# A change to a kernel

A Trainium2 kernel in Tile. Each change is traced through the code before it is run; then its result is given, and at the end why.

## The inputs

From the reference program:

~~~python
D_MODEL = 1024
BATCH = 1
SEQ = 256
DEPTH = 2
ATTN_HEADS = 8
ATTN_HEAD_DIM = 128
ATTN_WIDTH = ATTN_HEADS * ATTN_HEAD_DIM
MOBA_BLOCK = 256
MOBA_TOPK = 3
MOBA_QUERY_BLOCK = 32
SSM_HEADS = 16
SSM_HEAD_DIM = 64
SSM_WIDTH = SSM_HEADS * SSM_HEAD_DIM
SSM_GROUPS = 2
SSM_STATE = 128
SSM_CONV = 4
SSM_CHUNK = 128
SSM_CONV_CH = SSM_WIDTH + 2 * SSM_GROUPS * SSM_STATE
SGU_GROUPS = 8
SGU_GROUP_DIM = 128
SGU_WIDTH = SGU_GROUPS * SGU_GROUP_DIM
SGU_CHUNK = 128
N_BRANCHES = 3
FFN_HIDDEN = 2816
NORM_EPS = 1e-6
IN_SIZES = (ATTN_WIDTH, ATTN_WIDTH, ATTN_WIDTH, SSM_WIDTH, SSM_CONV_CH, SSM_HEADS,
            SGU_WIDTH, SGU_WIDTH, N_BRANCHES * D_MODEL)
IN_COLS = sum(IN_SIZES)
kernel_name = "hybrid_moba_ssd_gmlp_macaron_block"
F32 = jnp.float32
_drawn_inputs = setup_inputs
def setup_inputs(seed: int = 0) -> dict:
    key = jax.random.key(seed)
    ks = jax.random.split(key, 32)
    L = DEPTH
    def nrm(k, shape, scale):
        return jax.random.normal(k, shape, F32) * scale
    def gain(k, shape):
        return 1.0 + 0.05 * jax.random.normal(k, shape, F32)
    dt0 = jnp.exp(jax.random.uniform(ks[9], (L, SSM_HEADS), F32)
                  * (jnp.log(0.1) - jnp.log(0.001)) + jnp.log(0.001))
    return {
        "x": jax.random.normal(ks[0], (BATCH, SEQ, D_MODEL), F32),
        "ffn1_pre_g": gain(ks[1], (L, D_MODEL)),
        "ffn1_w_gu": nrm(ks[2], (L, D_MODEL, 2 * FFN_HIDDEN), D_MODEL ** -0.5),
        "ffn1_w_down": nrm(ks[3], (L, FFN_HIDDEN, D_MODEL), FFN_HIDDEN ** -0.5),
        "ffn1_post_g": gain(ks[4], (L, D_MODEL)),
        "mix_pre_g": gain(ks[5], (L, D_MODEL)),
        "w_in": nrm(ks[6], (L, D_MODEL, IN_COLS), D_MODEL ** -0.5),
        "conv_w": nrm(ks[7], (L, SSM_CONV, SSM_CONV_CH), SSM_CONV ** -0.5),
        "conv_b": nrm(ks[8], (L, SSM_CONV_CH), 0.02),
        "dt_bias": dt0 + jnp.log(-jnp.expm1(-dt0)),
        "a_log": jnp.log(jax.random.uniform(ks[10], (L, SSM_HEADS), F32, 1.0, 16.0)),
        "d_skip": gain(ks[11], (L, SSM_HEADS)),
        "ssm_norm_g": gain(ks[12], (L, SSM_WIDTH)),
        "sgu_ln_g": gain(ks[13], (L, SGU_WIDTH)),
        "sgu_ln_b": nrm(ks[14], (L, SGU_WIDTH), 0.02),
        "sgu_w": nrm(ks[15], (L, SGU_GROUPS, SGU_CHUNK, SGU_CHUNK), SGU_CHUNK ** -0.5),
        "sgu_b": gain(ks[16], (L, SGU_GROUPS, SGU_CHUNK)),
        "p_attn": nrm(ks[17], (L, ATTN_WIDTH, D_MODEL), ATTN_WIDTH ** -0.5),
        "p_ssm": nrm(ks[18], (L, SSM_WIDTH, D_MODEL), SSM_WIDTH ** -0.5),
        "p_sgu": nrm(ks[19], (L, SGU_WIDTH, D_MODEL), SGU_WIDTH ** -0.5),
        "w_out": nrm(ks[20], (L, D_MODEL, D_MODEL), D_MODEL ** -0.5),
        "mix_post_g": gain(ks[21], (L, D_MODEL)),
        "ffn2_pre_g": gain(ks[22], (L, D_MODEL)),
        "ffn2_w_gu": nrm(ks[23], (L, D_MODEL, 2 * FFN_HIDDEN), D_MODEL ** -0.5),
        "ffn2_w_down": nrm(ks[24], (L, FFN_HIDDEN, D_MODEL), FFN_HIDDEN ** -0.5),
        "ffn2_post_g": gain(ks[25], (L, D_MODEL)),
    }
def setup_inputs(seed=0):
    import zlib
    import numpy as np
    out = dict(_drawn_inputs(seed))
    spreads = {}
    factors = {'conv_b': 2.718, 'sgu_ln_g': 3.265, 'sgu_ln_b': 8.0}
    for name, (base, spread) in spreads.items():
        noise = np.random.default_rng([zlib.crc32(name.encode()), seed]).standard_normal(out[name].shape)
        drawn = base * np.exp(spread * noise) if base else spread * noise
        out[name] = __import__('jax').numpy.asarray(drawn.astype(out[name].dtype))
    for name, factor in factors.items():
        out[name] = (out[name] * factor).astype(out[name].dtype)
    return out
~~~

## The kernel

This version passes the check below.

~~~python
from contextlib import ExitStack
import numpy as np
import concourse.bass as bass
import concourse.tile as tile
from concourse import mybir
from concourse._compat import with_exitstack
F32 = mybir.dt.float32
BF16 = mybir.dt.bfloat16
F32R = mybir.dt.float32r
AF = mybir.ActivationFunctionType
ALU = mybir.AluOpType
AX = mybir.AxisListType
P = 128
L = 2
S = 256
NT = S // P
D = 1024
KD = D // P
FF = 2816
KF = FF // P
NH = 8
HD = 128
SH = 16
SP = 64
SG = 2
CT = 12
EPS = 1e-6
NEG = -1e30
C_GELU = 0.7978845608028654
A_GELU = 0.044715
FCH = [512] * 5 + [256]
C_ID, C_TRI, C_MASK, C_D0, C_D1, C_N = 0, 128, 256, 384, 512, 768
G_F1, G_MX, G_F2, G_SSM, G_CW, G_CB, G_SB, G_N = 0, 8, 16, 24, 32, 80, 92, 100
RAW, SPLIT, HOLD, LEAD, NEAR = 4, 10, 6, 2, 3
B4, B2 = 19, 6
@with_exitstack
def trunk(ctx, tc, a):
    nc = tc.nc
    V, A, G, T = nc.vector, nc.scalar, nc.gpsimd, nc.tensor
    cst = ctx.enter_context(tc.tile_pool(name="cst", bufs=1))
    ring = ctx.enter_context(tc.tile_pool(name="ring", bufs=1))
    big = ctx.enter_context(tc.tile_pool(name="big", bufs=1))
    sm = ctx.enter_context(tc.tile_pool(name="sm", bufs=2))
    psum = ctx.enter_context(tc.tile_pool(name="psum", bufs=1, space=bass.MemoryType.PSUM))
    ctx.enter_context(tc.manual_schedule())
    def b4(name, shape=(P, 1024), dt=F32):
        return big.tile(list(shape), dt, name=name, tag="b4", bufs=B4)
    def b2(name, shape=(P, 512), dt=F32):
        return big.tile(list(shape), dt, name=name, tag="b2", bufs=B2)
    def acc(name):
        return psum.tile([P, 512], F32, name=name, tag="acc", bufs=6)
    def accs(name):
        slots = {}
        def dst(key, t):
            if (key, t) not in slots:
                slots[key, t] = acc(name)
            return slots[key, t]
        return slots, dst
    def tr(name):
        return psum.tile([P, 512], F32, name=name, tag="tr", bufs=2)
    def small(name, n, dt=F32, bufs=2):
        return sm.tile([P, n], dt, name=name, tag=name, bufs=bufs)
    con = cst.tile([P, C_N], F32, name="con")
    par = cst.tile([P, L, G_N], F32, name="par")
    h = [cst.tile([P, D], F32, name=f"h{t}") for t in range(NT)]
    nc.scalar.dma_start(con, a["con"])
    nc.scalar.dma_start(par, a["par"].rearrange("l p g -> p l g"))
    for t in range(NT):
        nc.sync.dma_start(h[t], a["x"][t * P:(t + 1) * P, :])
    ident, tri, mask = (con[:, o:o + P] for o in (C_ID, C_TRI, C_MASK))
    alibi = [con[:, C_D0:C_D1], con[:, C_D1:C_N]]
    hpar = cst.tile([P, L, 3, SH], F32, name="hpar")
    nc.gpsimd.dma_start(hpar, bass.AP(tensor=a["hpar"].tensor, offset=a["hpar"].offset,
                                      ap=[[0, P], [1, L * 3 * SH]]))
    ones = cst.tile([P, P], F32, name="ones")
    G.memset(ones, 1.0)
    nhalf = cst.tile([P, 1], F32, name="nhalf")
    G.memset(nhalf, -0.5)
    trir = cst.tile([P, P], F32R, name="trir")
    def row(name, l, width=D):
        t = b4(f"row_{name}{l}")
        src = a[name]
        nc.gpsimd.dma_start(t[:, :width], bass.AP(tensor=src.tensor, offset=src.offset + l * width,
                                                  ap=[[0, P], [1, width]]))
        return t
    tasks = []
    def spawn(g, wait=0):
        e = [g, wait, False]
        tasks.append(e)
        return e
    def step(e):
        try:
            e[1] = next(e[0]) or 0
        except StopIteration:
            e[2] = True
            tasks.remove(e)
    def tick():
        for e in list(tasks):
            if e[2]:
                continue
            if e[1] > 0:
                e[1] -= 1
            else:
                step(e)
    def finish(*es):
        for e in es:
            while not e[2]:
                step(e)
    blocks = []
    for l in range(L):
        for n in range(44):
            blocks.append(a["gu1"][l, n])
        for n in range(KF):
            blocks.append(a["dn1"][l, n])
        for n in range(84 + 32):
            blocks.append(a["mix"][l, n])
        for n in range(44):
            blocks.append(a["gu2"][l, n])
        for n in range(KF):
            blocks.append(a["dn2"][l, n])
    NB = len(blocks)
    raws, parts = {}, {}
    todo = []
    def load(i):
        if i < NB:
            raws[i] = ring.tile([P, 1024], F32, name="raw", tag="raw", bufs=RAW)
            nc.sync.dma_start(raws[i], blocks[i])
    def split(i):
        if i >= NB:
            return
        hi = ring.tile([P, 1024], F32R, name="whi", tag="whi", bufs=SPLIT)
        lo = ring.tile([P, 1024], F32R, name="wlo", tag="wlo", bufs=SPLIT)
        w = raws.pop(i)
        A.copy(hi, w)
        V.tensor_tensor(lo, w, hi.bitcast(F32), op=ALU.subtract)
        parts[i] = (hi, lo)
        load(i + RAW)
    def done(i):
        del parts[i]
        todo.append(i + SPLIT)
    def need(i):
        while i not in parts:
            split(todo.pop(0))
    lead = [0]
    chains = [0]
    def pump():
        tick()
        if todo and (chains[0] == 0 or todo[0] - lead[0] <= NEAR):
            split(todo.pop(0))
    pos = [0]
    def unit(i, t, items, xh, xl, dst):
        hi, lo = parts[i]
        for k, off, n, key, first, last in items:
            o = dst(key, t)[:, :n]
            T.matmul(o, xh(k, t), hi[:, off:off + n], start=first, stop=False)
            T.matmul(o, xh(k, t), lo[:, off:off + n], start=False, stop=False)
            T.matmul(o, xl(k, t), hi[:, off:off + n], start=False, stop=last)
    def gemm(items, xh, xl, dst, head=0, tail=0, on_done=None):
        n = len(items)
        i0 = pos[0]
        pos[0] += n
        order = [(j, t, items[j]) for j in range(head, n - tail) for t in range(NT)]
        def by_tile(lo, hi):
            keys = sorted({it[3] for j in range(lo, hi) for it in items[j]})
            out = []
            for t in range(NT):
                if t == 0:
                    out += [(j, t, [it for it in items[j] if it[3] == key]) for key in keys for j in range(lo, hi)]
                else:
                    out += [(j, t, items[j]) for j in range(lo, hi)]
            return [p for p in out if p[2]]
        order = by_tile(0, head) + order + by_tile(n - tail, n)
        final = {j: n_ for n_, (j, _, _) in enumerate(order)}
        for n_, (j, t, part) in enumerate(order):
            need(i0 + j)
            lead[0] = max(lead[0], i0 + j)
            unit(i0 + j, t, part, xh, xl, dst)
            if final[j] == n_:
                done(i0 + j)
            if on_done is not None:
                for it in part:
                    if it[5]:
                        on_done(it[3], t)
            pump()
    def chunk(key, kt=KD, n=512):
        per = 1024 // n
        return [[(b * per + j, j * n, n, key, b * per + j == 0, b * per + j == kt - 1) for j in range(per)]
                for b in range(kt // per)]
    def rsqrt(ss, name, scale, eps=EPS, coef=1.0):
        ss = list(ss)
        v = small(name + "v", 1)
        G.tensor_scalar(v, ss[0], scale / coef ** 2, eps / coef ** 2, op0=ALU.mult, op1=ALU.add)
        if len(ss) > 1:
            G.tensor_scalar(v, ss[1], scale / coef ** 2, v, op0=ALU.mult, op1=ALU.add)
        r = small(name, 1, bufs=4)
        G.tensor_tensor(r, v, nhalf, op=ALU.pow)
        return r
    def sumsq(src, name):
        ss = small(name, 1, bufs=6)
        junk = b2("junk", (P, src.shape[-1]), BF16)
        A.activation(junk, src, AF.Square, accum_out=ss)
        return ss
    def to_parts(src, hi, lo, gcol=None, scale=None):
        for q in range(2):
            ps = tr("xtr")
            for j in range(4):
                k = q * 4 + j
                T.transpose(ps[:, j * P:(j + 1) * P], src[:, k * P:(k + 1) * P], ident)
            if gcol is None:
                o_h, o_l = (x[:, q * 4:q * 4 + 4, :] for x in (hi, lo))
                p3 = ps.rearrange("p (k t) -> p k t", k=4)
                if scale is None:
                    A.copy(o_h, p3)
                    V.tensor_tensor(o_l, p3, o_h.bitcast(F32), op=ALU.subtract)
                else:
                    A.activation(o_h, p3, AF.Copy, scale=scale)
                    V.scalar_tensor_tensor(o_l, p3, scale, o_h.bitcast(F32), op0=ALU.mult, op1=ALU.subtract)
            else:
                o_h, o_l = (x[:, q * 4:q * 4 + 4, :] for x in (hi, lo))
                xg = b2("xg", (P, 4, P))
                V.tensor_tensor(xg, ps.rearrange("p (k t) -> p k t", k=4),
                                gcol[:, q * 4:q * 4 + 4, None].to_broadcast([P, 4, P]), op=ALU.mult)
                A.copy(o_h, xg)
                V.tensor_tensor(o_l, xg, o_h.bitcast(F32), op=ALU.subtract)
            yield 0
    class XT:
        def __init__(self, name):
            self.hi, self.lo = {}, {}
            self.name = name
        def new(self, t):
            self.hi[t] = b4(f"{self.name}h{t}", (P, KD, P), F32R)
            self.lo[t] = b4(f"{self.name}l{t}", (P, KD, P), F32R)
            return self.hi[t], self.lo[t]
        def h(self, k, t):
            return self.hi[t][:, k, :]
        def l(self, k, t):
            return self.lo[t][:, k, :]
    def pre(t, x, r2, gcol):
        yield from to_parts(h[t], *x.new(t), gcol=gcol)
        yield 1
        r2[t] = rsqrt([sumsq(h[t], "s2")], "r2", 1.0 / D)
    class After:
        def __init__(self, slots, nxt):
            self.slots, self.nxt, self.ready, self.tasks = slots, nxt, set(), {}
        def __call__(self, key, t):
            self.ready.add((key, t))
            if t not in self.tasks:
                self.tasks[t] = spawn(self.run(t, *self.nxt))
        def run(self, t, grow, coef, x, r2, gcol, out):
            ss, pg = [], []
            for q in range(2):
                while (q, t) not in self.ready:
                    yield 0
                ss.append(sumsq(self.slots[q, t], "s1"))
                g = b2("pg")
                V.tensor_tensor(g, self.slots[q, t], grow[:, q * 512:q * 512 + 512], op=ALU.mult)
                pg.append(g)
                if q == 1:
                    chains[0] += 1
            r = rsqrt(ss, "r1", 1.0 / D, coef=coef)
            for q in range(2):
                c = slice(q * 512, q * 512 + 512)
                V.scalar_tensor_tensor(h[t][:, c], pg[q], r, h[t][:, c], op0=ALU.mult, op1=ALU.add)
                if out is not None:
                    nc.sync.dma_start(out[t * P:(t + 1) * P, c], h[t][:, c])
            if out is None:
                yield LEAD
                yield from to_parts(h[t], *x.new(t), gcol=gcol)
            chains[0] -= 1
            if out is None:
                yield 1
                r2[t] = rsqrt([sumsq(h[t], "s2")], "r2", 1.0 / D)
    def ffn(x, r2, nxt):
        hT = {}
        es = {}
        def evac(c, t, g, u, w):
            s = b2("silu")
            A.activation(s[:, :w], g[:, :w], AF.Silu, scale=r2[t])
            while u() is None:
                yield 0
            hh = b2("hh")
            V.scalar_tensor_tensor(hh[:, :w], u()[:, :w], r2[t], s[:, :w], op0=ALU.mult, op1=ALU.mult)
            yield 2
            n = w // P
            pt = tr("htr")
            for j in range(n):
                T.transpose(pt[:, j * P:(j + 1) * P], hh[:, j * P:(j + 1) * P], ident)
            if c not in hT:
                hT[c] = (b4("hTh", (P, NT, 4, P), F32R), b4("hTl", (P, NT, 4, P), F32R))
            hi, lo = (z[:, t, :n, :] for z in hT[c])
            p3 = pt[:, :w].rearrange("p (k t) -> p k t", k=n)
            A.copy(hi, p3)
            V.tensor_tensor(lo, p3, hi.bitcast(F32), op=ALU.subtract)
        def gated(c, w):
            slots, dst = accs("gu")
            full = {}
            def on_done(key, t):
                if key == 0:
                    es[c, t] = spawn(evac(c, t, slots[0, t], lambda: full.get(t), w))
                else:
                    full[t] = slots[1, t]
            gemm(chunk(0, n=w) + chunk(1, n=w), x.h, x.l, dst, head=HOLD if c == 0 else 0, on_done=on_done)
        for c, w in enumerate(FCH):
            gated(c, w)
        items = [[(k, 512 * j, 512, j, k == 0, k == KF - 1) for j in range(2)] for k in range(KF)]
        def hx(i):
            def get(k, t):
                finish(es[k // 4, t])
                return hT[k // 4][i][:, t, k % 4, :]
            return get
        slots, dst = accs("dn")
        after = After(slots, nxt)
        gemm(items, hx(0), hx(1), dst, tail=HOLD, on_done=after)
        return after.tasks
    def mixer(l, x, r2, nxt):
        pl = par[:, l, :]
        def project(name, head=0, nch=1):
            slots, dst = accs(name)
            items = []
            for c in range(nch):
                items += chunk(c)
            gemm(items, x.h, x.l, dst, head=head)
            return [[slots[c, t] for t in range(NT)] for c in range(nch)]
        halfr, rq = {}, {}
        def factors():
            for t in range(NT):
                halfr[t] = small("halfr", 1, bufs=4)
                G.tensor_scalar(halfr[t], r2[t], 0.5, 0.0, op0=ALU.mult, op1=ALU.add)
                rq[t] = small("rq", 1, bufs=4)
                G.tensor_scalar(rq[t], r2[t], float(HD) ** -0.5, 0.0, op0=ALU.mult, op1=ALU.add)
        def tokens(ps, scales, name):
            out = []
            for t in range(NT):
                o = b2(name)
                A.activation(o, ps[t], AF.Copy, scale=scales[t])
                out.append(o)
            return out
        def transposed(toks, place, eng):
            for t in range(NT):
                ps = tr("ctr")
                for j in range(4):
                    T.transpose(ps[:, j * P:(j + 1) * P], toks[t][:, j * P:(j + 1) * P], ident)
                p3 = ps.rearrange("p (k t) -> p k t", k=4)
                if eng == "a":
                    A.copy(place(t), p3)
                else:
                    V.tensor_copy(place(t), p3)
                yield 0
        xs = {}
        bc = {}
        st = {}
        def conv(c, ps):
            toks = tokens(ps, r2, "xtok")
            xpad = b4("xpad", (P, 4, 260))
            G.memset(xpad[:, :, 0:3], 0.0)
            yield 2
            yield from transposed(toks, lambda t: xpad[:, :, 3 + t * P:3 + (t + 1) * P], "a")
            o = b4("conv", (P, 4, S))
            w = lambda j, k: pl[:, G_CW + 4 * (4 * c + j) + k:G_CW + 4 * (4 * c + j) + k + 1]
            for j in range(4):
                ct = 4 * c + j
                A.activation(o[:, j, :], xpad[:, j, 3:3 + S], AF.Identity, scale=w(j, 3),
                             bias=pl[:, G_CB + ct:G_CB + ct + 1])
            for jj in (0, 2):
                for k in range(3):
                    for j in (jj, jj + 1):
                        V.scalar_tensor_tensor(o[:, j, :], xpad[:, j, k:k + S], w(j, k), o[:, j, :],
                                               op0=ALU.mult, op1=ALU.add)
                yield 1
            oT = b4("convs", (P, 4, S))
            A.activation(oT, o, AF.Silu)
            yield 5
            if c < 2:
                for t in range(NT):
                    if t not in xs:
                        xs[t] = b4(f"xs{t}")
                    pt = tr("xstr")
                    for j in range(4):
                        T.transpose(pt[:, j * P:(j + 1) * P], oT[:, j, t * P:(t + 1) * P], ident)
                    A.copy(xs[t][:, 512 * c:512 * c + 512], pt)
                    yield 0
            else:
                bc["T"] = oT
                pt = tr("btr")
                for g in range(SG):
                    T.transpose(pt[:, g * P:(g + 1) * P], oT[:, g, 0:P], ident)
                bc["b"] = b2("btok", (P, SG * P))
                A.copy(bc["b"], pt[:, :SG * P])
        def dt_project():
            raw = small("dtraw", KD * SH, bufs=1)
            nc.gpsimd.dma_start(raw, a["wdt"][l])
            hi, lo = small("dthi", KD * SH, F32R, 1), small("dtlo", KD * SH, F32R, 1)
            V.tensor_copy(hi, raw)
            V.tensor_tensor(lo, raw, hi.bitcast(F32), op=ALU.subtract)
            return hi, lo
        def dt_task(wdt):
            hi, lo = wdt
            ps = tr("dtps")
            for t in range(NT):
                o = ps[:, t * SH:(t + 1) * SH]
                for k in range(KD):
                    c = slice(k * SH, (k + 1) * SH)
                    T.matmul(o, x.h(k, t), hi[:, c], start=k == 0, stop=False)
                    T.matmul(o, x.h(k, t), lo[:, c], start=False, stop=False)
                    T.matmul(o, x.l(k, t), hi[:, c], start=False, stop=k == KD - 1)
            n = NT * SH
            v = small("dtv", n)
            for t in range(NT):
                V.scalar_tensor_tensor(v[:, t * SH:(t + 1) * SH], ps[:, t * SH:(t + 1) * SH], r2[t],
                                       hpar[:, l, 0, :], op0=ALU.mult, op1=ALU.add)
            av = small("dtav", n)
            V.scalar_tensor_tensor(av, v, -1.0, v, op0=ALU.mult, op1=ALU.max)
            e = small("dte", n)
            A.activation(e, av, AF.Exp, scale=-1.0)
            den = small("dtden", n)
            V.tensor_scalar(den, e, 2.0, None, op0=ALU.add)
            V.reciprocal(den, den)
            z = small("dtz", n)
            V.tensor_tensor(z, e, den, op=ALU.mult)
            z2 = small("dtz2", n)
            V.tensor_tensor(z2, z, z, op=ALU.mult)
            p = small("dtp", n)
            V.tensor_scalar(p, z2, 1.0 / 17, None, op0=ALU.mult)
            yield 0
            for m in (15, 13, 11, 9, 7, 5, 3):
                V.scalar_tensor_tensor(p, p, 1.0 / m, z2, op0=ALU.add, op1=ALU.mult)
            V.scalar_tensor_tensor(p, p, 1.0, z, op0=ALU.add, op1=ALU.mult)
            V.tensor_scalar(v, v, 0.0, None, op0=ALU.max)
            dt = small("dt", n)
            V.scalar_tensor_tensor(dt, p, 2.0, v, op0=ALU.mult, op1=ALU.add)
            ea = small("ea", SH)
            A.activation(ea, hpar[:, l, 1, :], AF.Exp)
            dta = small("dta", n)
            d3 = lambda q: q.rearrange("p (t h) -> p t h", t=NT)
            V.scalar_tensor_tensor(d3(dta), d3(dt), -1.0, ea[:, None, :].to_broadcast([P, NT, SH]),
                                   op0=ALU.mult, op1=ALU.mult)
            dh, dl = small("dtah", n, F32R), small("dtal", n, F32R)
            V.tensor_copy(dh, dta)
            V.tensor_tensor(dl, dta, dh.bitcast(F32), op=ALU.subtract)
            yield 3
            pa = tr("acs")
            T.matmul(pa[:, 0:n], tri, dta, start=True, stop=True)
            T.matmul(pa[:, n:n + SH], ones, dta[:, 0:SH], start=True, stop=True)
            nacs = small("nacs", n)
            V.tensor_scalar(nacs, pa[:, 0:n], -1.0, None, op0=ALU.mult)
            eac = small("eac", SH)
            A.activation(eac, pa[:, SH:n], AF.Exp)
            dec = small("dec", SH)
            V.tensor_tensor(dec, pa[:, n:n + SH], nacs[:, 0:SH], op=ALU.add)
            A.activation(dec, dec, AF.Exp)
            V.tensor_tensor(dec, dec, dt[:, 0:SH], op=ALU.mult)
            st.update(dt=dt, dh=dh, dl=dl, nacs=nacs, eac=eac, dec=dec)
        zs = {}
        def z_evac(c, ps):
            for t in range(NT):
                if t not in zs:
                    zs[t] = b4(f"zs{t}")
                A.activation(zs[t][:, 512 * c:512 * c + 512], ps[t], AF.Silu,
                             scale=r2[t])
            yield 0
        h3 = lambda q, n=SH: q.rearrange("p (h e) -> p h e", h=n)
        def ssd(ysx, rs):
            bT = lambda g, t: bc["T"][:, g, t * P:(t + 1) * P]
            cT = lambda g, t: bc["T"][:, 2 + g, t * P:(t + 1) * P]
            xdt = {}
            for t in range(NT):
                xdt[t] = b4(f"xdt{t}")
                G.tensor_tensor(h3(xdt[t]), h3(xs[t]),
                                st["dt"][:, t * SH:(t + 1) * SH, None].to_broadcast([P, SH, SP]), op=ALU.mult)
            xw = b4("xw")
            G.tensor_tensor(h3(xw), h3(xs[0]), st["dec"][:, :, None].to_broadcast([P, SH, SP]), op=ALU.mult)
            pc = tr("cb")
            for t in range(NT):
                for g in range(SG):
                    T.matmul(pc[:, (2 * t + g) * P:(2 * t + g + 1) * P], bT(g, t), cT(g, t), start=True, stop=True)
            cb = b2("cbt")
            A.copy(cb, pc)
            yield 1
            y = {}
            for t in range(NT):
                y[t] = b4(f"y{t}")
                G.tensor_tensor(h3(y[t]), h3(xs[t]), hpar[:, l, 2, :, None].to_broadcast([P, SH, SP]),
                                op=ALU.mult)
            ws = {}
            def weights(t, q):
                pb = tr("seg")
                for j in range(4):
                    c = t * SH + q * 4 + j
                    o = pb[:, j * P:(j + 1) * P]
                    T.matmul(o, st["dh"][:, c:c + 1].to_broadcast([P, P]), trir, start=True, stop=False)
                    T.matmul(o, st["dl"][:, c:c + 1].to_broadcast([P, P]), trir, start=False, stop=True)
                w = b2("ssw", (P, 4, P))
                V.tensor_tensor(w, pb.rearrange("p (h i) -> p h i", h=4),
                                mask[:, None, :].to_broadcast([P, 4, P]), op=ALU.add)
                for j in range(4):
                    c = t * SH + q * 4 + j
                    A.activation(w[:, j, :], w[:, j, :], AF.Exp, bias=st["nacs"][:, c:c + 1])
                cc = 2 * t + q // 2
                V.tensor_tensor(w, w, cb[:, None, cc * P:(cc + 1) * P].to_broadcast([P, 4, P]), op=ALU.mult)
                ws[t, q] = w
            state = b4("state")
            for t in range(NT):
                for g in range(SG):
                    weights(t, 2 * g)
                    yield 1
                    weights(t, 2 * g + 1)
                    if t == 0:
                        pst = tr("state")
                        T.matmul(pst, bc["b"][:, g * P:(g + 1) * P], xw[:, 512 * g:512 * g + 512],
                                 start=True, stop=True)
                        A.copy(state[:, 512 * g:512 * g + 512], pst)
                    yield 3
                    c = slice(512 * g, 512 * g + 512)
                    py = tr("yd")
                    for q in (2 * g, 2 * g + 1):
                        for j in range(4):
                            hh = q * 4 + j
                            T.matmul(py[:, (hh - 8 * g) * SP:(hh - 8 * g + 1) * SP], ws[t, q][:, j, :],
                                     xdt[t][:, hh * SP:(hh + 1) * SP], start=True, stop=True)
                        ws.pop((t, q))
                    V.tensor_tensor(y[t][:, c], py, y[t][:, c], op=ALU.add)
                    if t == 1:
                        po = tr("yo")
                        T.matmul(po, cT(g, 1), state[:, c], start=True, stop=True)
                        tmp = b2("yo")
                        V.tensor_tensor(h3(tmp, 8), h3(po, 8),
                                        st["eac"][:, 8 * g:8 * g + 8, None].to_broadcast([P, 8, SP]), op=ALU.mult)
                        V.tensor_tensor(y[t][:, c], y[t][:, c], tmp, op=ALU.add)
                    V.tensor_tensor(y[t][:, c], y[t][:, c], zs[t][:, c], op=ALU.mult)
                rs[t] = rsqrt([sumsq(y[t], "sy")], "rs", 1.0 / D, coef=0.5)
                yield 3
                yield from to_parts(y[t], *ysx.new(t), gcol=pl[:, G_SSM:G_SSM + 8])
        qk = {}
        def qk_evac(which, c, ps):
            toks = tokens(ps, rq if which == "q" else r2, "qtok")
            o = b4(f"{which}T", (P, 4, S))
            qk[which, c] = o
            yield 2
            yield from transposed(toks, lambda t: o[:, :, t * P:(t + 1) * P], "v")
        vv = {}
        def v_evac(c, ps):
            for t in range(NT):
                if t not in vv:
                    vv[t] = b4(f"v{t}")
                A.activation(vv[t][:, 512 * c:512 * c + 512], ps[t], AF.Copy, scale=r2[t])
            yield 0
        def attention(yax):
            for t in range(NT):
                n = (t + 1) * P
                per = 512 // n
                sc = {}
                mx = small("mx", NH)
                for g in range(2):
                    sc[g] = b4("sc", (P, 4, n))
                    for u in range(0, 4, per):
                        ps = tr("qk")
                        for j in range(per):
                            hh = u + j
                            T.matmul(ps[:, j * n:(j + 1) * n], qk["q", g][:, hh, t * P:(t + 1) * P],
                                     qk["k", g][:, hh, 0:n], start=True, stop=True)
                        for j in range(per):
                            hh = u + j
                            V.scalar_tensor_tensor(sc[g][:, hh, :], alibi[t], 2.0 ** -(4 * g + hh + 1),
                                                   ps[:, j * n:(j + 1) * n], op0=ALU.mult, op1=ALU.add)
                        yield 0
                    V.reduce_max(mx[:, 4 * g:4 * g + 4], sc[g], axis=AX.X)
                nmx = small("nmx", NH)
                V.tensor_scalar(nmx, mx, -1.0, None, op0=ALU.mult)
                den = small("den", NH)
                for g in range(2):
                    for j in range(4):
                        c = slice(4 * g + j, 4 * g + j + 1)
                        A.activation(sc[g][:, j, :], sc[g][:, j, :], AF.Exp, bias=nmx[:, c], accum_out=den[:, c])
                    yield 0
                rden = small("rden", NH)
                V.reciprocal(rden, den)
                ya = b4("ya")
                for g in range(2):
                    yield 1
                    pts = {}
                    for k in range(t + 1):
                        pt = tr("ptr")
                        for j in range(4):
                            T.transpose(pt[:, j * P:(j + 1) * P], sc[g][:, j, k * P:(k + 1) * P], ident)
                        pts[k] = b2("pT", (P, 4, P))
                        A.copy(pts[k], pt.rearrange("p (h q) -> p h q", h=4))
                        yield 0
                    yield 1
                    po = tr("pv")
                    for j in range(4):
                        hh = 4 * g + j
                        for k in range(t + 1):
                            T.matmul(po[:, j * P:(j + 1) * P], pts[k][:, j, :], vv[k][:, hh * HD:(hh + 1) * HD],
                                     start=k == 0, stop=k == t)
                    V.tensor_tensor(h3(ya[:, 512 * g:512 * g + 512], 4), h3(po, 4),
                                    rden[:, 4 * g:4 * g + 4, None].to_broadcast([P, 4, HD]), op=ALU.mult)
                yield 2
                yield from to_parts(ya, *yax.new(t))
        uu, vg = {}, {}
        def gelu_evac(store, name, c, ps):
            for t in range(NT):
                if t not in store:
                    store[t] = b4(f"{name}{t}")
                p1 = ps[t]
                xx = b2("gx")
                A.activation(xx, p1, AF.Copy, scale=r2[t])
                x2 = b2("gx2")
                A.activation(x2, p1, AF.Square, scale=r2[t])
                V.scalar_tensor_tensor(x2, x2, 1.0 / A_GELU, xx, op0=ALU.add, op1=ALU.mult)
                A.activation(x2, x2, AF.Tanh, scale=C_GELU * A_GELU)
                V.scalar_tensor_tensor(store[t][:, 512 * c:512 * c + 512], x2, 1.0, xx, op0=ALU.add, op1=ALU.mult)
                yield 0
        def sgu(ycx):
            lng, lnb = row("sgu_ln_g", l), row("sgu_ln_b", l)
            ws = b4("wsp", (P, 8, P))
            nc.gpsimd.dma_start(ws, a["sgw"][l].rearrange("g j i -> j g i"))
            G.tensor_tensor(ws, ws, tri[:, None, :].to_broadcast([P, 8, P]), op=ALU.mult)
            for t in range(NT):
                bs = small("bs", 12)
                for q in range(2):
                    V.bn_stats(bs[:, 6 * q:6 * q + 6], vg[t][:, 512 * q:512 * q + 512])
                mv = small("mv", 2)
                V.bn_aggr(mv, bs)
                rv = rsqrt([mv[:, 1:2]], "rv", 1.0, eps=4 * EPS)
                V.scalar_tensor_tensor(vg[t], vg[t], mv[:, 0:1], lng, op0=ALU.subtract, op1=ALU.mult)
                V.scalar_tensor_tensor(vg[t], vg[t], rv, lnb, op0=ALU.mult, op1=ALU.add)
                yield 3
                for q in range(2):
                    ps = tr("sv")
                    for j in range(4):
                        g = 4 * q + j
                        T.matmul(ps[:, j * P:(j + 1) * P], ws[:, g, :], vg[t][:, g * P:(g + 1) * P],
                                 start=True, stop=True)
                    for j in range(4):
                        g = 4 * q + j
                        o = uu[t][:, g * P:(g + 1) * P]
                        V.scalar_tensor_tensor(o, ps[:, j * P:(j + 1) * P], pl[:, G_SB + g:G_SB + g + 1], o,
                                               op0=ALU.add, op1=ALU.mult)
                    yield 0
                yield 2
                yield from to_parts(uu[t], *ycx.new(t), scale=0.5)
        merged = {}
        def gate_evac(store, c, ps, rs):
            for t in range(NT):
                g = b2("gate")
                A.activation(g, ps[t], AF.Tanh, scale=halfr[t])
                V.tensor_scalar(g, g, 1.0, 0.5 if rs is None else rs[t], op0=ALU.add, op1=ALU.mult)
                store[c, t] = g
            yield 0
        def merge(t, slots, ready, store, first, then=None):
            if first:
                merged[t] = b4(f"merged{t}")
            for c in range(2):
                while (c, t) not in ready:
                    yield 0
                o = merged[t][:, 512 * c:512 * c + 512]
                p1 = slots[c, t]
                if first:
                    V.tensor_tensor(o, p1, store[c, t], op=ALU.mult)
                else:
                    g = store[c, t]
                    V.tensor_tensor(g, p1, g, op=ALU.mult)
                    V.tensor_tensor(o, o, g, op=ALU.add)
            yield 0
            if then is not None:
                yield 2
                yield from to_parts(merged[t], *then.new(t))
        def branch(bx, rs, need, first=False, then=None):
            store = {}
            es = []
            for c in range(2):
                [ps] = project("gate")
                es.append(spawn(gate_evac(store, c, ps, rs)))
            finish(*need)
            finish(*es)
            slots, dst = accs("br")
            ready, out = set(), {}
            def on_done(key, t):
                ready.add((key, t))
                if t not in out:
                    out[t] = spawn(merge(t, slots, ready, store, first, then))
            gemm(chunk(0) + chunk(1), bx.h, bx.l, dst, tail=8 if then is not None else 0, on_done=on_done)
            return out
        wdt = dt_project()
        ysx, yax, ycx, mx = XT("ys"), XT("ya"), XT("yc"), XT("mg")
        rs = {}
        cv = []
        for c, ps in enumerate(project("xbc", head=HOLD, nch=2)):
            cv.append(spawn(conv(c, ps)))
        factors()
        cv.append(spawn(conv(2, project("xbc")[0])))
        ze = [spawn(z_evac(c, project("z")[0])) for c in range(2)]
        finish(*cv)
        dte = spawn(dt_task(wdt))
        at = [spawn(qk_evac("q", 0, project("q")[0]))]
        finish(dte, *ze)
        ss = spawn(ssd(ysx, rs))
        at.append(spawn(qk_evac("q", 1, project("q")[0])))
        for c in range(2):
            at.append(spawn(qk_evac("k", c, project("k")[0])))
        for c in range(2):
            at.append(spawn(v_evac(c, project("v")[0])))
        finish(ss)
        finish(*at)
        att = spawn(attention(yax))
        gl = []
        for c in range(2):
            gl.append(spawn(gelu_evac(vg, "vg", c, project("vg")[0])))
        for c in range(2):
            gl.append(spawn(gelu_evac(uu, "u", c, project("u")[0])))
        b0 = branch(ysx, rs, [ss, *gl], first=True)
        sg = spawn(sgu(ycx))
        b1 = branch(yax, None, [att, *b0.values()])
        b2_ = branch(ycx, None, [sg, *b1.values()], then=mx)
        ready = set()
        def mh(k, t):
            if t not in ready:
                finish(b2_[t])
                ready.add(t)
            return mx.h(k, t)
        slots, dst = accs("wo")
        after = After(slots, nxt)
        gemm(chunk(0) + chunk(1), mh, mx.l, dst, head=8, on_done=after)
        return after.tasks
    for i in range(RAW):
        load(i)
    x, r2 = XT("x"), {}
    first = [spawn(pre(t, x, r2, par[:, 0, G_F1:G_F1 + 8])) for t in range(NT)]
    for _ in range(2):
        step(first[0])
    for i in range(3):
        split(i)
    for _ in range(2):
        step(first[1])
    for i in range(3, SPLIT):
        split(i)
    finish(*first)
    V.tensor_copy(trir, tri)
    for l in range(L):
        def stage(name, coef, gpre, l=l):
            nx, nr = XT("x"), {}
            return nx, nr, (row(name, l), coef, nx, nr, gpre, a["out"] if gpre is None else None)
        nx, nr, nxt = stage("ffn1_post_g", 0.5, par[:, l, G_MX:G_MX + 8])
        tail = ffn(x, r2, nxt)
        x, r2 = guarded(nx, gate_on(tail, finish)), nr
        nx, nr, nxt = stage("mix_post_g", 1.0, par[:, l, G_F2:G_F2 + 8])
        tail = mixer(l, x, r2, nxt)
        x, r2 = guarded(nx, gate_on(tail, finish)), nr
        last = l == L - 1
        nx, nr, nxt = stage("ffn2_post_g", 0.5, None if last else par[:, l + 1, G_F1:G_F1 + 8])
        tail = ffn(x, r2, nxt)
        if last:
            finish(*tail.values())
        else:
            x, r2 = guarded(nx, gate_on(tail, finish)), nr
def gate_on(tail, finish):
    seen = set()
    def wait(t):
        if t not in seen:
            finish(tail[t])
            seen.add(t)
    return wait
class guarded:
    def __init__(self, x, wait):
        self.x, self.wait = x, wait
    def h(self, k, t):
        self.wait(t)
        return self.x.h(k, t)
    def l(self, k, t):
        return self.x.l(k, t)
def _chunks(w, n=512):
    lay, k, cols = w.shape
    per = 1024 // n
    v = w.reshape(lay, k // (per * P), per, P, cols // n, n).transpose(0, 4, 1, 3, 2, 5)
    return v.reshape(lay, cols // n, k // (per * P), P, 1024)
def _gated(w):
    parts = []
    c0 = 0
    for n in FCH:
        for half in (0, FF):
            parts.append(_chunks(w[:, :, half + c0:half + c0 + n], n)[:, 0])
        c0 += n
    return np.ascontiguousarray(np.concatenate(parts, axis=1))
def _constants():
    i = np.arange(P)
    con = np.zeros((P, C_N), np.float32)
    con[:, C_ID:C_ID + P] = np.eye(P)
    con[:, C_TRI:C_TRI + P] = i[:, None] <= i[None, :]
    con[:, C_MASK:C_MASK + P] = np.where(i[:, None] <= i[None, :], 0.0, NEG)
    for o, t in ((C_D0, 0), (C_D1, 1)):
        q, k = t * P + i[:, None], np.arange((t + 1) * P)[None, :]
        con[:, o:o + (t + 1) * P] = np.where(k <= q, k - q, NEG)
    return con
def _arrays(i):
    f = {k: np.ascontiguousarray(v, dtype=np.float32) for k, v in i.items()}
    w = f["w_in"]
    cut = np.cumsum([0, 1024, 1024, 1024, 1024, 1536, 16, 1024, 1024, 1024, 1024, 1024])
    q, k, v, z, xbc, dt, u, vg, g0, g1, g2 = (w[:, :, s:e] for s, e in zip(cut[:-1], cut[1:]))
    order = [xbc, z, q, k, v, vg, u, g1, f["p_ssm"], g0, f["p_attn"], g2, f["p_sgu"], f["w_out"]]
    mix = [_chunks(m).reshape(L, -1, P, 1024) for m in order]
    col = lambda m: m.reshape(L, -1, P).transpose(0, 2, 1)
    par = np.concatenate(
        [col(f["ffn1_pre_g"]), col(f["mix_pre_g"]), col(f["ffn2_pre_g"]), col(f["ssm_norm_g"]),
         f["conv_w"].reshape(L, 4, CT, P).transpose(0, 3, 2, 1).reshape(L, P, 48),
         col(f["conv_b"]), f["sgu_b"].transpose(0, 2, 1)], axis=2)
    return {
        "x": f["x"].reshape(S, D),
        "con": _constants(),
        "par": par,
        "hpar": np.stack([f["dt_bias"], f["a_log"], f["d_skip"]], axis=1),
        "gu1": _gated(f["ffn1_w_gu"]),
        "dn1": f["ffn1_w_down"].reshape(L, KF, P, D),
        "gu2": _gated(f["ffn2_w_gu"]),
        "dn2": f["ffn2_w_down"].reshape(L, KF, P, D),
        "mix": np.concatenate(mix, axis=1),
        "wdt": dt.reshape(L, KD, P, SH).transpose(0, 2, 1, 3).reshape(L, P, KD * SH),
        "sgw": f["sgu_w"].transpose(0, 1, 3, 2),
        "ffn1_post_g": f["ffn1_post_g"],
        "mix_post_g": f["mix_post_g"],
        "ffn2_post_g": f["ffn2_post_g"],
        "sgu_ln_g": f["sgu_ln_g"],
        "sgu_ln_b": f["sgu_ln_b"],
    }
def kernel(**inputs):
    import concourse.bacc as _bacc
    from concourse.bass_utils import run_bass_kernel_spmd as _run
    nc = _bacc.Bacc("TRN2", target_bir_lowering=False, num_devices=1)
    arrays, a = {}, {}
    for name, v in _arrays(inputs).items():
        v = np.ascontiguousarray(v)
        arrays[f"in_{name}"] = v
        a[name] = nc.dram_tensor(f"in_{name}", v.shape, mybir.dt.from_np(v.dtype), kind="ExternalInput").ap()
    a["out"] = nc.dram_tensor("out_0", (S, D), F32, kind="ExternalOutput").ap()
    with tile.TileContext(nc) as tc:
        trunk(tc, a)
    r = _run(nc, [arrays], core_ids=[0])
    return r.results[0]["out_0"].reshape(1, S, D)
~~~

## The check

Each version is built for the chip and then run in the instruction-level simulator with its race detector on. The run must end, and the outputs must be finite and agree with the reference within bounds. A version can fail by a data race, a semaphore race, a deadlock, NaN or inf, wrong values, a read of memory that it has not written, or a refusal by the build. The simulator fills memory that was never written with NaN and refuses most reads of bytes that still belong to an earlier tile. Tile gives a tile its slot at its first write; tiles of one tag take their slots in the order in which the code first writes them, while other ready work may be reordered; a deadlock over slots is found when the kernel is built.

## Change 1, to the kernel above

~~~diff
--- before.py
+++ after.py
@@ -80,7 +80,7 @@
     def row(name, l, width=D):
         t = b4(f"row_{name}{l}")
         src = a[name]
-        nc.gpsimd.dma_start(t[:, :width], bass.AP(tensor=src.tensor, offset=src.offset + l * width,
+        nc.sync.dma_start(t[:, :width], bass.AP(tensor=src.tensor, offset=src.offset + l * width,
                                                   ap=[[0, P], [1, width]]))
         return t
     tasks = []
@@ -280,7 +280,7 @@
                 yield 0
             hh = b2("hh")
             V.scalar_tensor_tensor(hh[:, :w], u()[:, :w], r2[t], s[:, :w], op0=ALU.mult, op1=ALU.mult)
-            yield 2
+            yield 3
             n = w // P
             pt = tr("htr")
             for j in range(n):
@@ -312,6 +312,22 @@
         after = After(slots, nxt)
         gemm(items, hx(0), hx(1), dst, tail=HOLD, on_done=after)
         return after.tasks
+    def dt_weights(l):
+        raw = small("dtraw", KD * SH, bufs=1)
+        nc.sync.dma_start(raw, a["wdt"][l])
+        yield 20
+        hi, lo = small("dthi", KD * SH, F32R, 1), small("dtlo", KD * SH, F32R, 1)
+        V.tensor_copy(hi, raw)
+        V.tensor_tensor(lo, raw, hi.bitcast(F32), op=ALU.subtract)
+        wdt[l] = hi, lo
+    wdt = {}
+    def spatial_weights(l):
+        ws = b4("wsp", (P, 8, P))
+        nc.sync.dma_start(ws, a["sgw"][l].rearrange("g j i -> j g i"))
+        yield 10
+        G.tensor_tensor(ws, ws, tri[:, None, :].to_broadcast([P, 8, P]), op=ALU.mult)
+        wsp[l] = ws
+    wsp = {}
     def mixer(l, x, r2, nxt):
         pl = par[:, l, :]
         def project(name, head=0, nch=1):
@@ -386,13 +402,6 @@
                     T.transpose(pt[:, g * P:(g + 1) * P], oT[:, g, 0:P], ident)
                 bc["b"] = b2("btok", (P, SG * P))
                 A.copy(bc["b"], pt[:, :SG * P])
-        def dt_project():
-            raw = small("dtraw", KD * SH, bufs=1)
-            nc.gpsimd.dma_start(raw, a["wdt"][l])
-            hi, lo = small("dthi", KD * SH, F32R, 1), small("dtlo", KD * SH, F32R, 1)
-            V.tensor_copy(hi, raw)
-            V.tensor_tensor(lo, raw, hi.bitcast(F32), op=ALU.subtract)
-            return hi, lo
         def dt_task(wdt):
             hi, lo = wdt
             ps = tr("dtps")
@@ -612,9 +621,7 @@
                 yield 0
         def sgu(ycx):
             lng, lnb = row("sgu_ln_g", l), row("sgu_ln_b", l)
-            ws = b4("wsp", (P, 8, P))
-            nc.gpsimd.dma_start(ws, a["sgw"][l].rearrange("g j i -> j g i"))
-            G.tensor_tensor(ws, ws, tri[:, None, :].to_broadcast([P, 8, P]), op=ALU.mult)
+            ws = wsp[l]
             for t in range(NT):
                 bs = small("bs", 12)
                 for q in range(2):
@@ -681,7 +688,6 @@
                     out[t] = spawn(merge(t, slots, ready, store, first, then))
             gemm(chunk(0) + chunk(1), bx.h, bx.l, dst, tail=8 if then is not None else 0, on_done=on_done)
             return out
-        wdt = dt_project()
         ysx, yax, ycx, mx = XT("ys"), XT("ya"), XT("yc"), XT("mg")
         rs = {}
         cv = []
@@ -691,7 +697,7 @@
         cv.append(spawn(conv(2, project("xbc")[0])))
         ze = [spawn(z_evac(c, project("z")[0])) for c in range(2)]
         finish(*cv)
-        dte = spawn(dt_task(wdt))
+        dte = spawn(dt_task(wdt[l]))
         at = [spawn(qk_evac("q", 0, project("q")[0]))]
         finish(dte, *ze)
         ss = spawn(ssd(ysx, rs))
@@ -703,12 +709,14 @@
         finish(ss)
         finish(*at)
         att = spawn(attention(yax))
+        gw = spawn(spatial_weights(l))
         gl = []
         for c in range(2):
             gl.append(spawn(gelu_evac(vg, "vg", c, project("vg")[0])))
         for c in range(2):
             gl.append(spawn(gelu_evac(uu, "u", c, project("u")[0])))
         b0 = branch(ysx, rs, [ss, *gl], first=True)
+        finish(gw)
         sg = spawn(sgu(ycx))
         b1 = branch(yax, None, [att, *b0.values()])
         b2_ = branch(ycx, None, [sg, *b1.values()], then=mx)
@@ -741,7 +749,9 @@
             nx, nr = XT("x"), {}
             return nx, nr, (row(name, l), coef, nx, nr, gpre, a["out"] if gpre is None else None)
         nx, nr, nxt = stage("ffn1_post_g", 0.5, par[:, l, G_MX:G_MX + 8])
+        dtw = spawn(dt_weights(l))
         tail = ffn(x, r2, nxt)
+        finish(dtw)
         x, r2 = guarded(nx, gate_on(tail, finish)), nr
         nx, nr, nxt = stage("mix_post_g", 1.0, par[:, l, G_F2:G_F2 + 8])
         tail = mixer(l, x, r2, nxt)
~~~

### Trace

1. The diff in order.
   - `row` moves its DMA from `nc.gpsimd` to `nc.sync`. The b4 tile and bytes are the same.
   - `evac` waits `yield 3` instead of `yield 2` before its transposes (b2 `hh`, tr `htr`).
   - New `dt_weights(l)` makes `dtraw`, `dthi` and `dtlo` (bufs 1, load on sync) and stores `wdt[l]`. `dt_project` goes.
   - New `spatial_weights(l)` makes the b4 tile `wsp`, loads it on sync, multiplies by `tri` on G and stores `wsp[l]`. `sgu` reads `wsp[l]`.
   - `dt_task(wdt[l])` replaces the local.
   - `gw` is spawned right after `att` and finished before `sg`.
   - `dtw` is spawned before the first `ffn` of each layer and finished after it.

2. `row` on sync: is a broadcast source with `ap=[[0, P], [1, width]]` legal there? It is a plain fp32 copy with no cast or accumulate, and the Trainium skill's DMA page ties only accumulate and cast to GpSimd. The destination names each element once. Legal.

3. `yield 3`: does b2 (6 slots) overflow? In a 512-wide chunk, 8 blocks by 2 tiles give 16 units. `silu` is written at ticks 6 and 7, and `hh` at 14 and 15. The transposes now come at 18 and 19 instead of 17 and 18. The 256-wide chunk writes its `silu` at its ticks 2 and 3, which are those same ticks. At most four b2 tiles stand together. The last chunk's `hT` is first needed at k = 20, and `finish(es[k // 4, t])` precedes that read. Closed.

4. `dt_weights`: who writes `wdt[l]` before `dt_task(wdt[l])`? `finish(dtw)` runs the generator to its end before `mixer` is called. No assignment to `wdt` remains in `mixer`, so the closure name resolves to the dictionary. For l = 1, the bufs=1 tiles are rewritten after layer 0's `dt_task` has been traced to its end by `finish(dte, *ze)`. Tile orders copy and subtraction. Closed.

5. Names and operands of `spatial_weights`: G multiplies SBUF by SBUF, no PSUM. `wsp[l]` is set before `sgu`, since `finish(gw)` comes first. `ws` inside `ssd` is its own local. The open matter is the slot, because `wsp` now lives from the start of the `vg` projection, where it formerly started after `b0`.

6. b4 tiles standing when `att` and `gw` are spawned, after `finish(ss)` and `finish(*at)`:
   - x, 4 (the gates of all three branches still read it);
   - `ysx`, 4 (read by the gemm of `b0`);
   - `row_mix_post_g`, 1;
   - q0, q1, k0, k1, 4;
   - v0, v1, 2.

   That is 15 of `B4` = 19. `zs`, `xs`, `xdt`, `y`, `state` and the conv tiles have had their last readers.

7. Ticks from the spawn. Each project is 4 blocks by 2 tiles, so 8 ticks: vg c0 is 1–8, vg c1 9–16, u c0 17–24.
   - Attention t = 0: `sc` g0 at 1, `sc` g1 at 2, transposes of g0 at 7, `ya` first written at 10, transposes of g1 at 12, `ya` g1 at 15. `yield 2` leads to `to_parts` at 18 (q = 0) and 19 (q = 1). At 20 t = 1 starts with `qk` matmuls.
   - `gw`: `wsp` first written by its DMA at 1.
   - `gelu_evac`: vg0 at 9, vg1 at 10.

8. Tick 10: 15 + sc1 + `wsp` + vg0 + `ya` = 19, and vg1 is a twentieth. Does this stop? The write of vg1 waits on V. PE can reach the tick 12 transposes: sc1 was exponentiated at tick 4 and a tr slot is available, as the tick 10 `pv` is read by V ahead of vg1. Those transposes are sc1's last readers, so a slot comes back. This place passes.

9. Check of that method on the passing code at tick 18: 15 + vg 2 + `ya` = 18, then the `yax` hi part is 19 and the lo part 20, one above 19. It still runs, because PE can put both halves of `xtr` in the two tr slots, after which `ya` has no reader left and lo gets its slot. At tick 20 sc0 is again a twentieth tile, and the two `qk` groups of g0 on PE release q0 and k0. So the constant 19 has exactly this look-ahead and nothing more at tick 18.

10. Tick 18 after the change: 15 + vg 2 + `ya` + `wsp` = 19 before `yax` is written. In `to_parts(ya, *yax.new(t))` the branch taken is `A.copy(o_h, p3)` then `V.tensor_tensor(o_l, p3, ...)`.
   - hi is the twentieth. PE fills `xtr` q = 0 and `xtr` q = 1 (both tr slots), `ya` is released, and hi takes its slot. Standing: x 4, `ysx` 4, row 1, q/k 4, v 2, vg 2, `wsp` 1, hi 1 = 19.
   - lo needs another slot. Which can be released without lo?

11. Each holder in turn.
   - q and k: last readers are the t = 1 `qk` matmuls at ticks 20–23. The first calls `tr("qk")`. Both tr slots hold `xtr`, and the q = 0 one is released only after V's lo subtraction reads it. PE waits there.
   - v: read by `pv` of t = 1, later on PE.
   - x and `ysx`: read by gates and by `b0`'s gemm, later on PE.
   - vg and `wsp`: read in `sgu`, after `b0`.
   - row: read in `After`, at the end of the mixer.
   - hi: read in the `yax` branch.

   Could a different tile take the freed slot first, sparing lo? Tiles of one tag are first written in code order, and lo follows hi directly, so no reordering helps. lo waits for a b4 slot, the slot waits for PE's `qk`, `qk` waits for a tr slot, and that waits for lo. The cycle is closed.

12. Could `wsp` be released or delayed? Its first write is at tick 1 in code order, ahead of vg and `yax`, and its last readers are the `sv` matmuls of both `t` in `sgu`. It holds its slot throughout.

13. Weighing: the renamed weights, the sync loads and the longer wait close. The earlier `wsp` tile adds one b4 tile to a stretch with none to spare, and the cycle in layer 0's mixer is met on every schedule keeping tag order. The build's slot allocation is expected to find a deadlock first.

Verdict before the run: it deadlocks (chance of passing: 5 in 100).

### Result

The version deadlocked.

~~~text
DeadlockException: Deadlock detected!
Tile raw_3382 (needed by I-3383, InstDMACopy from kernel.py::127) is waiting for a slot of tag 'raw' (without tag= or offset=, a tile's tag is its name) of pool 'ring' (bufs=4); all of that tag's slots are held by raw_3271, raw_3297, raw_3315, raw_3339.
Tile yal0_3363 (needed by I-3370, InstTensorTensor from kernel.py::214) is waiting for a slot of tag 'b4' of pool 'big' (bufs=19); all of that tag's slots are held by kT_2717, kT_2860, qT_2418, qT_2589, row_mix_post_g0_1646, v0_3018, v1_3020, vg0_3238, vg1_3259, wsp_3129, xh0_1585, xh1_1674, xl0_1586, xl1_1675, yah0_3362, ysh0_2737, ysh1_3059, ysl0_2738, ysl1_3060.
Tile qk_3405 (needed by I-3406, InstMatmult from kernel.py::568) is waiting for a slot of tag 'tr' of pool 'psum' (bufs=2); all of that tag's slots are held by xtr_3364, xtr_3390.
If the tiles on a line above must be live at the same time, raise bufs= for their tag or give some of them another tag.
  line 844, in kernel: with tile.TileContext(nc) as tc:
~~~

## Trying a fix

Step 11 found this cycle: `yal0_3363` waits for one of the 19 b4 slots, one held by `wsp_3129`; `qk_3405` waits for tr, held by `xtr_3364` and `xtr_3390`. The early `gw` spawn set it off. The repair is to write `wsp` after attention releases its tiles, yet prefetch it.

~~~diff
--- before.py
+++ after.py
@@ -710,5 +710,4 @@
         finish(*at)
         att = spawn(attention(yax))
-        gw = spawn(spatial_weights(l))
         gl = []
         for c in range(2):
@@ -716,4 +715,5 @@
         for c in range(2):
             gl.append(spawn(gelu_evac(uu, "u", c, project("u")[0])))
+        gw = spawn(spatial_weights(l), wait=12)
         b0 = branch(ysx, rs, [ss, *gl], first=True)
         finish(gw)
~~~

Attention ends at tick 43, leaving x 4, `ysx` 4, row 1, vg 2, u 2 and `yax` 4: 17. `wsp` comes at tick 45 as the eighteenth. In `b0`, `merged1` is a twentieth, but PE can reach the last t = 0 unit without it: its blocks are already split and its acc slots are free, so `ysx` gives slots back. The later count in `sgu` matches the passing code. The remaining risk is that look-ahead, or the sync row loads in layer 1. Chance of passing: 86 in 100.

The patched version passed the check.

The run confirms that a later first write of `wsp` clears the cycle, and that `merged1` gets a slot, on both layers; it was not run on a chip. The patch cures the fault for the check by changing when a slot is taken. It gives up the overlap of the load with the vg and u projections but keeps it ahead of `sgu`. That `wait=12` is needed beyond the move was not tested alone.

## Why change 1 failed

The rule that decides goes with the slot order stated under "The check": when all slots of a tag are held, the next tile of that tag waits until every accessor of one holder is done, whatever other pool that accessor itself waits on. Before the change, the tile from `ws = b4("wsp", (P, 8, P))` was first written in `sgu`, traced after `b0`. By then attention and the gemm of `b0` had given back their tiles, so `yax` kept its look-ahead.

On a chip. The build stops while the instructions are being ordered, so no program exists and nothing reaches a chip.

The trace in hindsight. The forecast before the run was right, and steps 10 and 11 decided it.

Step 3 is false for the first chunk when it says that `silu` is written at ticks 6 and 7: with `head=HOLD if c == 0` the first six blocks run tile by tile, so `silu` comes at ticks 3 and 9 there. Its bound of four b2 tiles still holds, because `hh` still comes at 14 and 15. The slip had no effect here.

The raw wait was not forecast. It is consistent with a weight stream stalled behind the cycle (likely). The patched version keeps the sync loads, the earlier dt weights and `yield 3`, and it passes, so none of them is a fault by itself.

To carry over. When the first write of a tile is moved earlier in a kernel with fixed slots per tag, list every tile of its tag alive at each later first write, and check that some slot can come free without waiting for that write, be it through an engine's queue or through the slots of another pool or tag.
